# A change to a kernel

A Trainium2 kernel in raw Bass. Each change is traced through the code before it is run; then its result is given, and at the end why.

## The inputs

From the reference program:

~~~python
D_MODEL = 2048
BATCH = 1
SEQ = 256
DEPTH = 1
MEM_LEN = 256
MIX_W = D_MODEL
LRU_W = MIX_W // 4
LRU_BLOCKS = 4
LRU_CONV = 4
LRU_C = 8.0
ML_W = 3 * MIX_W // 8
ML_HEADS = 4
ML_DH = ML_W // ML_HEADS
ML_QKV_BLOCK = 4
ML_CONV = 4
ML_CHUNK = 128
MO_W = MIX_W - LRU_W - ML_W
MO_HEADS = 6
MO_DH = MO_W // MO_HEADS
MOBA_BLOCK = 256
MOBA_TOPK = 3
MOBA_Q_CHUNK = 16
XA_HEADS = 4
XA_DH = 128
XA_W = XA_HEADS * XA_DH
RMS_EPS = 1e-6
LN_EPS = 1e-5
NEG_INF = -1e30
SPLIT_SIZES = (LRU_W, LRU_W, ML_W, ML_W, ML_W, ML_HEADS, ML_HEADS, MO_W, MO_W, MO_W, MO_W)
IN_COLS = sum(SPLIT_SIZES)
SPLIT_POINTS = tuple(int(v) for v in np.cumsum(SPLIT_SIZES)[:-1])
DEPTH_2 = 2
GRID_W = 64
CTX_LEN = 256
N_MIXERS = 2
N_POOL_LAYERS = (DEPTH_2 + N_MIXERS - 1) // N_MIXERS
N_MLA_LAYERS = DEPTH_2 // N_MIXERS
POOL_WIDTH = D_MODEL
POOL_GROUPS = 4
POOL_GROUP_DIM = POOL_WIDTH // POOL_GROUPS
POOL_WINDOWS = (2, 4, 8, 16)
MLA_HEADS = 16
Q_LORA_RANK = 512
KV_LORA_RANK = 512
Q_BLOCK = 128
def setup_inputs(seed=0):
    out = dict(first_inputs(seed))
    for name, value in second_inputs(seed + 1).items():
        if name != "x":
            out[name + "_2"] = value
    return out
def setup_inputs(seed=0):
    import zlib
    import numpy as np
    out = dict(_drawn_inputs(seed))
    spreads = {}
    factors = {'mix_norm_g': 2.87,
     'lru_ba': 8.0,
     'lru_bx': 8.0,
     'ml_conv_b': 5.031,
     'ml_bi': 64.0,
     'ml_norm_g': 7.864,
     'xa_norm_g': 8.0,
     'mem_norm_g': 8.0,
     'ada_b_2': 3.274,
     'pool_b_grp_2': 8.0,
     'mla_q_norm_2': 3.429}
    for name, (base, spread) in spreads.items():
        noise = np.random.default_rng([zlib.crc32(name.encode()), seed]).standard_normal(out[name].shape)
        drawn = base * np.exp(spread * noise) if base else spread * noise
        out[name] = jnp.asarray(drawn.astype(out[name].dtype))
    for name, factor in factors.items():
        out[name] = (out[name] * factor).astype(out[name].dtype)
    return out
~~~

## The kernel

This version passes the check below. Parts that the changes do not touch are left out, as marked.

~~~python
from contextlib import ExitStack
import numpy as np
import concourse.bass as bass
from concourse import mybir
F32 = mybir.dt.float32
F32R = mybir.dt.float32r
ACT = mybir.ActivationFunctionType
ALU = mybir.AluOpType
AX = mybir.AxisListType
P = 128
T = 256
D = 2048
KD = D // P
GW = 512
KC = 4
# ... lines 16 to 31 left out
        self.src = src
# ... lines 33 to 60 left out
def vectors(a):
    v = lambda ap: ap.rearrange("(k p) -> k p", p=P)
    m = lambda ap: ap.rearrange("j (k p) -> (j k) p", p=P)
    return [
        ("mem_g", v(a["mem_norm_g"][0]), 16), ("mix_g", v(a["mix_norm_g"][0]), 16),
# ... lines 66 to 78 left out
XAK, XAV = 32, 36
MQ, MK, MV, MZ = 40, 46, 52, 58
CT0 = 16
# ... lines 82 to 86 left out
class Steps:
    def __init__(self, sem, order):
        self.sem, self.order, self.done = sem, {key: n + 1 for n, key in enumerate(order)}, 0
        self.chain = None
    def inc(self, ins, *key):
        self.done += 1
        assert self.order[key] == self.done, (key, self.order[key], self.done)
        ins.then_inc(self.sem, 1)
        if self.chain:
            self.chain.wait_ge(self.sem, self.done)
    def wait(self, eng, *key):
        eng.wait_ge(self.sem, self.order[key])
def build(nc, a, out):
# ... lines 100 to 103 left out
    kv = Product("kv", wkv, 4, 2, 4, 1, "copy1", half=1, dest=XAK, banks=5)
# ... lines 105 to 107 left out
    mixo = Product("mixo", w_out, 4, 4, 4, 1, "add1", half=1, dest=0, banks=5)
# ... lines 109 to 112 left out
    pgate = [Product(f"pgate{g}", pw_in, 4, 1, 4, 2, "gate2", dest=("y", 4 * g), col0=D + g * GW, banks=6) for g in range(4)]
# ... lines 114 to 127 left out
    products = [kv, win_a, win_b, win_c, mixo, xq, xo] + pool_chain + [cq, mg01, ckv, kr, mg23]
    for j in range(8):
        products += [uq[j], ukv[j]]
    products += [mo]
    plan(products)
# ... lines 133 to 140 stand in the diff
        for key in keys + [(p.name, i, j) for i in range(p.groups) for j in range(p.chunks)]:
            n = 1 if key in keys else SPARSE[p].get(key[1:], 0) if p in SPARSE else ada.get(p, 0)
            UNITS[key] = list(range(unit, unit + n))
            unit += n
# ... lines 145 to 148 left out
    with ctx:
        def sb(name, shape, dt=F32):
            return ctx.enter_context(nc.sbuf_tensor(name, shape, dt))
        def sem(name):
            return ctx.enter_context(nc.semaphore(name))
        all_steps = []
        def steps(name, order):
            st = Steps(sem(name), order)
            all_steps.append((name, st))
            return st
        BIG = sb("big", [P, NB, T])
        XS = sb("operand", [P, KD, 2, 2 * T], F32R)
# ... lines 161 to 168 left out
        PV = sb("vectors", [P, 4 * P])
        V, place, at = {}, {}, 0
        for name, _, n in VEC:
            if at % P + n > P:
                at += P - at % P
            V[name], place[name] = PV[:, at:at + n], at
# ... lines 175 to 177 left out
        MODS = sb("modulations", [P, 6, KD])
# ... lines 179 to 182 left out
        ones = sb("ones", [P, P])
        RST = sb("rstd", [P, T])
        small = sb("small", [P, 64])
        EPS = small[:, 60:61]
        EPSLN = small[:, 61:62]
        EPSSQ = small[:, 62:63]
        PB = [ctx.enter_context(nc.psum_tensor(f"bank{i}", [P, 512], F32)) for i in range(8)]
        raw_ready = [[sem(f"raw_ready{n}{h}") for h in range(2)] for n in range(2)]
        hi_ready, lo_ready, chunk_done, tile_done = sem("hi_ready"), sem("lo_ready"), sem("chunk_done"), sem("tile_done")
        dve_freed, act_freed = sem("bank_freed_dve"), sem("bank_freed_act")
        gate_ready, resid = sem("gate_ready"), sem("residual_step")
        ada_loaded = [sem("ada_loaded0"), sem("ada_loaded1")]
        ada_summed, rows_moved, rows_turned = sem("ada_summed"), sem("ada_rows_moved"), sem("ada_rows_turned")
        rows_added = sem("ada_last_rows_added")
        ada_link = sem("ada_link")
        freed = {"dve": dve_freed, "act": act_freed}
        consts_in, vec_in = [sem(f"consts_in{n}") for n in range(3)], [sem("vec_in_act"), sem("vec_in_pool")]
        tok_in = [[sem(f"tok_in{q}{n}") for n in range(4)] for q in range(3)]
        tr_done, tr_free = sem("transposed"), sem("transpose_moved")
        hf_ready, xh_ready, xs_ready = sem("normed"), sem("operand_high"), sem("operand_ready")
        out_done, md = sem("out_done"), sem("modulation_step")
# ... lines 204 to 238 left out
        def act_high(act, p, i, j):
            c = p.chunk0 + p.chunks * i + j
            slot = c % 2
            for h in range(2):
                act.wait_ge(raw_ready[slot][h], 16 * (c // 2 + 1))
                if c >= 2:
                    act.wait_ge(chunk_done, 2 * (c - 2) + h + 1)
                ks = slice(2 * h, 2 * h + 2)
                for view in packed(p):
                    ins = nc.scalar.activation(view(HI[:, slot, ks, :], False), view(RAW[:, slot, ks, :], True), ACT.Copy)
                ins.then_inc(hi_ready, 1)
        def dve_low(dve, p, i, j):
            c = p.chunk0 + p.chunks * i + j
            slot = c % 2
            for h in range(2):
                dve.wait_ge(hi_ready, 2 * c + h + 1)
                ks = slice(2 * h, 2 * h + 2)
                for view in packed(p):
                    ins = nc.vector.tensor_sub(view(LO[:, slot, ks, :], False), view(RAW[:, slot, ks, :], True),
                                               view(HI[:, slot, ks, :], False).bitcast(F32))
                ins.then_inc(lo_ready, 1)
# ... lines 260 to 284 left out
        def act_evac(act, p, i, only=None):
            for n in range(p.tiles) if only is None else [only]:
                if p.kind == "copy1":
                    wait_tile(act, p, i, n)
                    nc.scalar.activation(dest_ap(p, i, n), PB[p.bank[i, n]][:, 0:T], ACT.Copy).then_inc(act_freed, 1)
                elif p.kind == "copy2":
# ... lines 291 to 298 left out
                    nc.scalar.activation(d, src, ACT.Copy).then_inc(act_freed, 1)
                elif p.kind == "grp":
# ... lines 301 to 304 left out
                    nc.scalar.activation(dest_ap(p, i, n), PB[p.bank[i, n]][:, :], ACT.Identity,
                                         bias=PBS[:, k:k + 1], scale=V["pool_s"][:, k:k + 1]).then_inc(act_freed, 1)
                elif p.kind == "gain2":
                    wait_tile(act, p, i, n)
                    k, d, bank = 4 * i + n, dest_ap(p, i, n), PB[p.bank[i, n]]
                    if k == 0:
                        act.wait_ge(md, GATES0)
                    for q in range(2):
                        nc.scalar.activation(d[:, q * T:(q + 1) * T], bank[:, q * T:(q + 1) * T], ACT.Copy,
                                             scale=MODS[:, 4 + q, k:k + 1])
                    if k >= 3:
                        po_dve.wait(act, "s", k - 2)
                    nc.scalar.activation(ACC2 if k == 0 else SQ2[k % 2], bank[:, :], ACT.Square).then_inc(act_freed, 1)
                elif p.kind == "gain1":
                    wait_tile(act, p, i, n)
                    k, bank = 4 * i + n, PB[p.bank[i, n]]
                    if k == 0:
                        act.wait_ge(md, GATES1)
# ... lines 323 to 325 left out
                    nc.scalar.activation(ACC1 if k == 0 else SQ1[k % 4], bank[:, 0:T], ACT.Square).then_inc(act_freed, 1)
# ... lines 327 to 336 left out
        def dve_evac(dve, p, i, only=None):
            for n in range(p.tiles) if only is None else [only]:
# ... lines 339 to 345 left out
                elif p.kind == "root1":
                    wait_tile(dve, p, i, n)
                    nc.vector.tensor_tensor(d, PB[p.bank[i, n]][:, 0:T], RST[:, :], ALU.mult).then_inc(dve_freed, 1)
# ... lines 349 to 368 left out
        def dve_ada(dve, p, i, j):
            for u in UNITS[p.name, i, j]:
                dve_unit(dve, u)
        def pe_ada(pe, b):
            pe.wait_ge(ada_link, 32 * (b + 1))
            if b in (16, 24):
                pe.wait_ge(rows_moved, 1 if b == 16 else 2)
            layer, m = divmod(b, 24)
            for v in range(2):
                r = 24 * v + m
                if b < 40:
                    ins = pe.matmul(PB[4][0:48, 256 * layer:256 * layer + 256], PICK[:, 47 - r:95 - r], ACC[:, v, :],
                                    start=m == 0 and v == 0, stop=m in (23, 15) and v == 1, skip_group_check=True)
                else:
                    ins = pe.matmul(PB[3][0:48, 0:256], PICK[:, 47 - r:95 - r], ACC[:, v, :], start=v == 0, stop=v == 1)
            ins.then_inc(ada_summed, 1)
# ... lines 385 to 388 left out
        def act_rows(act, turn, layer, slabs):
            act.wait_ge(ada_summed, slabs)
            nc.scalar.activation(ROWS[turn], PB[4][0:48, 256 * layer:256 * layer + 256], ACT.Copy).then_inc(rows_moved, 1)
# ... lines 392 to 399 left out
        def pe_rows(pe, turn):
            if turn < 3:
                pe.wait_ge(rows_moved, turn + 1)
            else:
                pe.wait_ge(rows_added, 8)
            for n in range(2):
                ins = pe.transpose(PB[TURN_BANK[turn]][:, 48 * n:48 * n + 48],
                                   (ROWS[turn] if turn < 3 else LAST_ROWS)[:, n * P:(n + 1) * P], ident[0:48, 0:48])
            ins.then_inc(rows_turned, 1)
        def pe_block(pe, p, i, j, n, k):
            slot = (p.chunk0 + p.chunks * i + j) % 2
            bank = PB[p.bank[i, n]]
            kk = p.korder[j] * KC + k
# ... lines 413 to 491 left out
        def dve_product(dve, p):
            for i in range(p.groups):
                for j in range(p.chunks):
                    if unprimed(p, i, j):
                        dve_low(dve, p, i, j)
                    dve_ada(dve, p, i, j)
# ... lines 498 to 504 left out
        XDEST = {0: CT0, 1: 0, 2: CT0}
# ... lines 506 to 512 left out
        def pe_turn(pe, q, kk):
            n, banks = 8 * q + kk, TURNED_BANK[q]
            pe.wait_ge(tok_in[q][kk // 2], 16)
            if n >= len(banks):
                pe.wait_ge(tr_free, n - len(banks) + 1)
            for s in range(4):
                k, h = 2 * kk + s // 2, s % 2
                ins = pe.transpose(PB[banks[kk % len(banks)]][:, s * P:(s + 1) * P], tok(q)[:, h, k * P:(k + 1) * P], ident[:, :])
            ins.then_inc(tr_done, 1)
        def act_turn(act, q, kk):
            banks = TURNED_BANK[q]
            act.wait_ge(tr_done, 8 * q + kk + 1)
            d = BIG[:, XDEST[q] + 2 * kk:XDEST[q] + 2 * kk + 2, :].rearrange("p k t -> p (k t)")
            nc.scalar.activation(d, PB[banks[kk % len(banks)]][:, :], ACT.Copy).then_inc(tr_free, 1)
# ... lines 527 to 531 left out
        def hf_tile(n, k):
            return BIG[:, n.get("work", HF0) + k % 4, :]
        def act_norm_high(act, n, first=0, last=None):
            for k in range(first, n["nk"] if last is None else last):
                act.wait_ge(hf_ready, n["hf0"] + k + 1)
                if n["shift"] is None:
                    nc.scalar.activation(n["dst"](k, 0), hf_tile(n, k), ACT.Copy).then_inc(xh_ready, 1)
                else:
                    nc.scalar.activation(n["dst"](k, 0), hf_tile(n, k), ACT.Identity, bias=n["shift"](k)).then_inc(xh_ready, 1)
        def dve_operand(dve, n, first, last):
            def low(k):
                dve.wait_ge(xh_ready, n["xh0"] + k + 1)
                hf, hi, lo = hf_tile(n, k), n["dst"](k, 0).bitcast(F32), n["dst"](k, 1)
                if n["shift"] is None:
                    nc.vector.tensor_sub(lo, hf, hi).then_inc(xs_ready, 1)
                else:
                    nc.vector.scalar_tensor_tensor(lo, hf, n["shift"](k), hi, ALU.add, ALU.subtract).then_inc(xs_ready, 1)
            for k in range(first, last):
                if k >= 4:
                    dve.wait_ge(xs_ready, n["xs0"] + k - 3)
                nc.vector.scalar_tensor_tensor(hf_tile(n, k), src_tiles(n, k), n["gain"](k), n["rst"],
                                               ALU.mult, ALU.mult).then_inc(hf_ready, 1)
                if k > first:
                    low(k - 1)
            low(last - 1)
        xs_dst = lambda half: (lambda k, part: XS[:, k, part, half * T:(half + 1) * T])
        ps_dst = lambda half: (lambda k, part: PS[:, k, part, half * T:(half + 1) * T])
        vcol = lambda name: (lambda k: V[name][:, k:k + 1])
        mod = lambda r: (lambda k: MODS[:, r, k:k + 1])
        norms = {
            "pre0c": dict(src=(CT0, 1), nk=16, gain=mod(1), shift=mod(3), dst=xs_dst(1), work=56),
            "pre0": dict(src=(0, 1), nk=16, gain=mod(0), shift=mod(2), dst=xs_dst(0)),
            "pre1": dict(src=(0, 1), nk=16, gain=mod(0), shift=mod(2), dst=xs_dst(0)),
            "pre1c": dict(src=(CT0, 1), nk=16, gain=mod(1), shift=mod(3), dst=xs_dst(1)),
            "ckv": dict(src=(40, 2), nk=4, gain=vcol("kv_g"), shift=None, dst=ps_dst(0)),
            "ckvc": dict(src=(41, 2), nk=4, gain=vcol("kv_g"), shift=None, dst=ps_dst(1)),
            "cq": dict(src=(32, 2), nk=4, gain=vcol("q_g"), shift=None, dst=xs_dst(1)),
        }
        hf = 0
        for n in norms.values():
            n.update(hf0=hf, xh0=hf, xs0=hf)
            hf += n["nk"]
        RX, RY, RXC, RKV, RQ = tile(68), BIG[:, 76:78, :].rearrange("p a t -> p (a t)"), tile(76), \
            BIG[:, 20:22, :].rearrange("p a t -> p (a t)"), tile(22)
        own = {"pre0c": tile(76), "pre1": RX, "pre1c": RXC, "ckv": RKV[:, 0:T], "ckvc": RKV[:, T:2 * T], "cq": RQ}
# ... lines 577 to 583 stand in the diff
            for name, src, n in VEC[0:12] if part == 0 else VEC[12:24]:
                b, r = place[name] // P, place[name] % P
                eng.dma_start(VROW[r:r + n, b * P:(b + 1) * P], src).then_inc(vec_in[part], 16)
        def dve_setup(dve):
            setup.inc(nc.vector.memset(VROW, 0.0), "rows")
            setup.inc(nc.vector.memset(ones[:, :], 1.0), "ones")
            setup.inc(nc.vector.memset(EPS, RMS_EPS), "eps")
            setup.inc(nc.vector.memset(EPSLN, LN_EPS), "epsln")
            setup.inc(nc.vector.memset(EPSSQ, RMS_EPS * RMS_EPS), "epssq")
            setup.inc(nc.vector.memset(PICK[:, :], 0.0), "pick0")
# ... lines 594 to 606 stand in the diff
        def pe_front(pe):
            pe.wait_ge(consts_in[0], 16)
            for kk in range(8):
                pe_turn(pe, 0, kk)
            pe.wait_ge(vec_in[0], 16 * 12)
            pe.wait_ge(vec_in[1], 16 * 12)
            for b in range(4):
                ins = pe.transpose(PB[7][:, b * P:(b + 1) * P], VROW[:, b * P:(b + 1) * P], ident[:, :])
# ... lines 615 to 646 stand in the diff
                act_turn(act, 0, kk)
                if kk % 2:
                    q = kk // 2
                    if q >= 2:
# ... lines 651 to 713 stand in the diff
            act_product(act, win_a, former=kv, last=False)
            act_product(act, win_b, former=win_a)
        def dve_front(dve):
# ... lines 717 to 725 stand in the diff
                front_act.wait(dve, "h" + key, q)
                x, half = (four_of(CT0, q), 1) if key == "m" else (HFX[q % 2], 0)
                st.inc(v.tensor_sub(operand_of(half, q, 1), x, operand_of(half, q, 0).bitcast(F32)), "l" + key, q)
            front_act.wait(dve, "rm")
            st.inc(v.reciprocal(RST[:, :], RST[:, :]), "rm")
# ... lines 731 to 733 left out
            dve_low(dve, kv, 0, 1)
# ... lines 735 to 738 left out
            dve_low(dve, kv, 0, 2)
            low("m", 3)
            dve.wait_ge(sc_act, 2)
            setup.inc(v.tensor_tensor(SC[:, :, :], SC[:, :, :], PV[:, CCOL:CCOL + 32].rearrange("p (v k) -> p v k", v=2),
                                      ALU.mult), "silu")
            assert place["c"] == CCOL and place["c_ctx"] == CCOL + 16
            setup.wait(dve, "silu")
# ... lines 746 to 769 stand in the diff
            sp_turn(sp, 0, a["mem"][0])
            sp_turn(sp, 1, a["x"][0])
            sp_product(sp, kv)
            sp_product(sp, win_a)
            sp_product(sp, win_b)
        ends = {"pe": sem("stage_end_pe"), "act": sem("stage_end_act"), "dve": sem("stage_end_dve")}
# ... lines 776 to 805 left out
        mw_in = sem("ml_w_in")
        SEL = BIG[0:4, 16:18, :].rearrange("p a t -> p (a t)")
        gb = small[:, 56:58]
        CCOL = 32
        sp4, spt, spz, spz2 = small[:, 0:4], small[:, 4:8], small[:, 8:12], small[:, 12:16]
# ... lines 811 to 814 left out
        gb_in = sem("gate_bias_in")
# ... lines 816 to 823 left out
        def dve_conv(dve, st, src, dst, w, b, taps, key):
            st.inc(nc.vector.tensor_scalar(dst, src, w(3), b, ALU.mult, ALU.add), "c3", key)
            for j in (2, 1, 0):
                s = 3 - j
                st.wait(dve, f"c{j + 1}", key)
                st.inc(nc.vector.scalar_tensor_tensor(dst[:, s:T], src[:, 0:T - s], w(j), dst[:, s:T], ALU.mult, ALU.add),
                       f"c{j}", key)
        def dve_lru(dve):
            v = nc.vector
            for b in range(4):
                dve_conv(dve, lru_dve, tile(LX + b), xc(b), lambda j: V["lru_conv_w"][:, 4 * j + b:4 * j + b + 1],
                         V["lru_conv_b"][:, b:b + 1], 4, b)
# ... lines 836 to 891 left out
        split_hi, split_lo = sem("split_high"), sem("split_low")
# ... lines 893 to 898 left out
        def act_split(act, name, k, src, dst):
            nc.scalar.activation(dst, src, ACT.Copy).then_inc(split_hi, 1)
        def dve_split(dve, name, k, src, dst, hi):
            dve.wait_ge(split_hi, splits[name] + k + 1)
            nc.vector.tensor_sub(dst, src, hi.bitcast(F32)).then_inc(split_lo, 1)
# ... lines 904 to 909 left out
        fg_in, sel_in, lw_in = sem("forget_rows_in"), sem("sel_in"), sem("lru_w_in")
# ... lines 911 to 1185 left out
        dist_in = sem("distances_in")
        class Attn:
            def __init__(self, name, heads, q, k, v, biased, outs, gates):
# ... lines 1189 to 1195 left out
                self.dve = steps(name + "_dve", ([("z", h) for h in range(heads)] if gates else []) +
                                 ([("l", 0)] if biased else []) + [("mx", 0), ("nm", 0)] +
                                 [x for h in range(heads) for x in [("rs", h), ("nr", h, 0), ("nr", h, 1)] +
                                  ((([("l", h + 1)] if biased else []) + [("mx", h + 1), ("nm", h + 1)]) if h + 1 < heads else [])
# ... lines 1200 to 1207 left out
        AST = small[:, 46:56]
        def out_operand(A, h, part):
            return XS[:, 10 + h, part, T:2 * T] if A.gates else PS[:, h, part, 0:T]
        def pe_attn(pe, A):
# ... lines 1212 to 1226 left out
            for h in range(A.heads):
# ... lines 1228 to 1238 left out
                if h:
                    A.dve.wait(pe, "o", h - 1)
                for kt in range(2):
                    ins = pe.matmul(PB[7][:, 0:T], tile(A.v + h)[:, kt * P:(kt + 1) * P], A.PT(h)[:, kt, :],
# ... lines 1243 to 1249 stand in the diff
                for h in range(A.heads):
                    A.act.inc(s(tile(16 + h), tile(A.outs + h), ACT.Sigmoid), "z", h)
            for h in range(A.heads):
                A.pe.wait(act, "v", h)
                A.act.inc(s(tile(A.v + h), PB[6 + h % 2][:, 0:T], ACT.Copy), "v", h)
            for h in range(A.heads):
                if h == 1:
                    prime(act, "moba" if A.gates else "cross", act_high)
                m = AST[:, 4 * (h % 2):4 * (h % 2) + 4]
                A.dve.wait(act, "nm", h)
                for qt in range(2):
                    src = A.L(h)[:, qt, :] if A.biased else PB[5][:, qt * T:(qt + 1) * T]
                    A.act.inc(s(A.L(h)[:, qt, :], src, ACT.Exp, bias=m[:, qt:qt + 1], scale=scale_o,
# ... lines 1263 to 1266 left out
                A.act.inc(s(A.PT(h).rearrange("p a t -> p (a t)"), PB[6][:, :], ACT.Copy), "pt", h)
                if not A.gates:
                    act_norm_high(act, norms["pre0c"], 8 + 2 * h, 10 + 2 * h)
# ... lines 1270 to 1272 left out
        def dve_attn(dve, A):
# ... lines 1274 to 1281 left out
            def maxima(h):
# ... lines 1283 to 1291 left out
                st.inc(v.tensor_scalar(m[:, 0:2], m[:, 0:2], -scale_o, None, ALU.mult), "nm", h)
            maxima(0)
            for h in range(A.heads):
                if h == 1:
                    prime(dve, "moba" if A.gates else "cross", dve_low)
# ... lines 1297 to 1305 left out
                if not A.gates:
                    dve_operand(dve, norms["pre0c"], 8 + 2 * h, 10 + 2 * h)
# ... lines 1308 to 1315 left out
        quarter = four_of
        MODS0, GATES0, MODS1, GATES1 = 8, 12, 18, 22
        def dve_mods(dve, l, turn):
            v = nc.vector
            dve.wait_ge(rows_turned, turn + 1)
            two = lambda ap: ap.rearrange("p (b n) -> p b n", n=2)
            for w in range(2):
                v.tensor_tensor(two(MODS[:, 2 + w, :]), turned(turn)[:, w, 0:8, :], two(V[f"ada_b{l}"][:, 0:16]), ALU.add).then_inc(md, 1)
                v.tensor_tensor(two(MODS[:, w, :]), turned(turn)[:, w, 8:16, :], two(V[f"ada_b{l}"][:, 16:32]), ALU.add).then_inc(md, 1)
                mdc[0] += 2
                dve.wait_ge(md, mdc[0])
                v.scalar_tensor_tensor(MODS[:, w, :], MODS[:, w, :], 1.0, V[f"pre{l}"], ALU.add, ALU.mult).then_inc(md, 1)
                mdc[0] += 1
        GFS = MODS[:, 4, :]
        def dve_final_gains(dve):
            v = nc.vector
            dve.wait_ge(md, mdc[0])
            v.tensor_tensor(MODS[:, 0, :], MODS[:, 0, :], V["final_g"], ALU.mult).then_inc(md, 1)
            v.tensor_tensor(GFS, V["final_g"], V["final_g"], ALU.mult).then_inc(md, 1)
            mdc[0] += 2
        def dve_gates(dve, l, turn):
# ... lines 1337 to 1339 left out
            for w in range(2):
                v.tensor_tensor(two(MODS[:, 4 + w, :]), turned(turn)[:, w, 16:24, :], two(V[f"ada_b{l}"][:, 32:48]), ALU.add).then_inc(md, 1)
                mdc[0] += 1
                dve.wait_ge(md, mdc[0])
                v.tensor_tensor(MODS[:, 4 + w, :], MODS[:, 4 + w, :], V[f"post{l}"], ALU.mult).then_inc(md, 1)
                mdc[0] += 1
        mix_act = steps("mixo_act_steps", [x for k in range(16) for x in (("h", k), ("s", k))])
        ctx_act = steps("ctx_act_steps", [("s", q) for q in range(4)] + [("r",), ("gf",)])
        root_act = steps("cross_root", [("r",)])
        mix_dve = steps("mixo_dve_steps", [("l", k) for k in range(16)])
        ctx_dve = steps("ctx_dve_steps", [("r",), ("rx",)])
# ... lines 1351 to 1357 stand in the diff
                    mix_act.wait(pe, "s", 4 * i + n)
                    ins = pe.matmul(PB[5][:, 0:T], ones[:, :], SQM[n], start=i == 0 and n == 0, stop=i == 3 and n == 3)
                mix_pe.inc(ins, "s", i)
# ... lines 1361 to 1387 stand in the diff
            s = nc.scalar.activation
            def operand(i):
                for n in range(4):
                    k = 4 * i + n
                    act.wait_ge(dve_freed, mixo.free0 + k + 1)
                    mix_act.inc(s(XS[:, k, 0, 0:T], tile(k), ACT.Copy, scale=V["xa_g"][:, k:k + 1]), "h", k)
                    if n == 0 and i:
                        mix_pe.wait(act, "s", i - 1)
                    mix_act.inc(s(SQM[n], tile(k), ACT.Square), "s", k)
            sp_turn(act, 2, a["ctx_2"][0])
            for i in range(4):
                for j in range(4):
# ... lines 1400 to 1419 stand in the diff
                act_high(act, xq, 0, j)
# ... lines 1421 to 1431 stand in the diff
            v = nc.vector
            def operand(i):
                for n in range(4):
                    k = 4 * i + n
                    mix_act.wait(dve, "h", k)
                    mix_dve.inc(v.scalar_tensor_tensor(XS[:, k, 1, 0:T], tile(k), V["xa_g"][:, k:k + 1],
                                                       XS[:, k, 0, 0:T].bitcast(F32), ALU.mult, ALU.subtract), "l", k)
            for i in range(4):
# ... lines 1440 to 1448 stand in the diff
                        operand(i - 1)
                    dve_ada(dve, mixo, i, j)
            for j in range(4):
                dve_low(dve, xq, 0, j)
# ... lines 1453 to 1464 stand in the diff
            dve_evac(dve, xq, 0)
        xo_act = steps("xo_act_steps", [("s", k) for k in range(16)] + [("r",)] + [("x", q) for q in range(4)] + [("r1",)])
        xo_pe = steps("xo_pe", [("s", i) for i in range(4)] + [("r1",)])
        xo_dve = steps("xo_dve_steps", [("r",)] + [("x", q) for q in range(1, 4)] + [("r1",)] + [("x1", k) for k in range(16)])
        def pe_xo(pe):
            def sums(i):
                for n in range(4):
                    xo_act.wait(pe, "s", 4 * i + n)
                    ins = pe.matmul(PB[5][:, 0:T], ones[:, :], SQM[n], start=i == 0 and n == 0, stop=i == 3 and n == 3)
                xo_pe.inc(ins, "s", i)
            for i in range(4):
                pe_chunk(pe, xo, i, 0, slab_after(xo, i, 0))
                if i >= 2:
                    sums(i - 2)
            sums(2)
            sums(3)
            pe_pools(pe)
        def act_xo(act):
            def squares(i):
                for n in range(4):
# ... lines 1485 to 1488 left out
                    xo_act.inc(nc.scalar.activation(SQM[n], tile(k), ACT.Square, scale=GFS[:, k:k + 1]), "s", k)
            act.dma_start(EDGE, a["pool_edges"].to_broadcast([P, 4, 16])).then_inc(edges_in, 16)
            for i in range(4):
                if unprimed(xo, i, 0):
                    act_high(act, xo, i, 0)
                if i:
                    squares(i - 1)
            act_high(act, pu[3], 0, 0)
            squares(3)
            xo_pe.wait(act, "s", 3)
            xo_act.inc(nc.scalar.activation(RST[:, :], PB[5][:, 0:T], ACT.Sqrt, bias=EPSSQ, scale=1.0 / D), "r")
            act_norm_high(act, norms["pre0"], 0, 4)
            act_pools(act)
        def dve_xo(dve):
            for i in range(4):
                if unprimed(xo, i, 0):
                    dve_low(dve, xo, i, 0)
                if i:
                    dve_evac(dve, xo, i - 1)
                dve_ada(dve, xo, i, 0)
            dve_low(dve, pu[3], 0, 0)
            dve_evac(dve, xo, 3)
            xo_act.wait(dve, "r")
            xo_dve.inc(nc.vector.reciprocal(RST[:, :], RST[:, :]), "r")
            xo_dve.wait(dve, "r")
            dve_operand(dve, norms["pre0"], 0, 4)
# ... lines 1515 to 1521 left out
        PBS = small[:, 0:16]
        edges_in = sem("edge_factors_in")
# ... lines 1524 to 1699 left out
        def pe_pools(pe):
            for p in pool_chain:
# ... lines 1702 to 1706 left out
                if p is pu[3]:
                    ready = lambda e, j: e.wait_ge(xs_ready, norms["pre0"]["xs0"] + 4 * j + 4)
# ... lines 1709 to 1734 left out
        def act_latents(act):
# ... lines 1736 to 1782 left out
            for i in range(2):
                for j in range(4):
# ... lines 1785 to 1791 left out
                    if i == 1 and j == 0:
                        act_evac(act, mg23, 0)
                        post_pe.wait(act, "kv")
# ... lines 1795 to 1801 left out
        def dve_latents(dve):
# ... lines 1803 to 1814 left out
            post_act.wait(dve, "rx")
# ... lines 1816 to 1860 left out
        def pe_latents(pe):
            xs = lambda n, k: pe.wait_ge(xs_ready, norms[n]["xs0"] + k)
            def sums(bank, src, c0=0):
                for k in range(4):
                    ins = pe.matmul(PB[bank][:, c0:c0 + T], ones[:, :], BIG[:, src + k, :], start=k == 0, stop=k == 3,
                                    skip_group_check=True)
                return ins
# ... lines 1868 to 1910 left out
        rope_in = sem("rope_in")
# ... lines 1912 to 1930 left out
        def dve_rope(dve, x, names, key):
# ... lines 1932 to 1934 left out
            st.wait(dve, names[1], *key)
# ... lines 1936 to 1940 left out
        before = lambda j, u, n: divmod(4 * j + u - n, 4)
# ... lines 1942 to 2019 left out
        def act_pairs(act):
            s = nc.scalar.activation
            def exponentials(a, u):
                m = AST[:, 2 * (u % 2):2 * (u % 2) + 2]
                la_dve.wait(act, "nm", a, u)
# ... lines 2025 to 2083 left out
                st.inc(v.tensor_scalar(m[:, 0:1], m[:, 0:1], -mla_scale, None, ALU.mult), "nm", a, u)
# ... lines 2085 to 2153 left out
        out_t, out_c = sem("out_turned"), sem("out_copied")
# ... lines 2155 to 2160 left out
        def act_mo(act):
# ... lines 2162 to 2170 left out
            for n in range(8):
                k4, h = n // 2, n % 2
                act.wait_ge(out_t, n + 1)
                nc.scalar.activation(OUTT[:, h, 512 * k4:512 * (k4 + 1)], PB[6 + n % 2][:, :], ACT.Copy).then_inc(out_c, 1)
# ... lines 2175 to 2193 left out
        def pe_mo(pe):
            pe_rows(pe, 3)
            pe_product(pe, mo)
            pe.wait_ge(md, GATES1)
# ... lines 2198 to 2268 left out
        def _(dve):
# ... lines 2270 to 2276 left out
            stages_ = dict(front=dve_front, lru=lru, mgates=dve_mgates, mproj=dve_mproj, mheads=dve_mheads,
                           mfinish=dve_mfinish, win_c=lambda e: dve_product(e, win_c), moba=lambda e: dve_attn(e, mo_att),
                           mixo=dve_mixo, cross=lambda e: dve_attn(e, xa_att), xo=dve_xo, latents=dve_latents, pairs=dve_pairs,
# ... lines 2280 to 2328 left out
~~~

## The check

Each version is built for the chip and then run in the instruction-level simulator with its race detector on. The run must end, and the outputs must be finite and agree with the reference within bounds. A version can fail by a data race, a semaphore race, a deadlock, NaN or inf, wrong values, a read of memory that it has not written, or a refusal by the build. The simulator fills memory that was never written with NaN and refuses most reads of bytes that still belong to an earlier tile. The race detector takes semaphore waits and drains, with what follows from them, as order. Queue order serves between TensorE's matmuls and transposes, except in the row-tile case below; on another engine it does not order a compute instruction's write after an earlier compute instruction's read, whatever the distance. It also counts as data races, when nothing orders them, two engines on one PSUM bank and 32-partition quadrant, reads included; two matmuls from different row tiles of one tiling mode into one bank and quadrant; and two Pool instructions in which different Q7 cores both read or both write the same 16 partitions, the cores being counted from each operand's start partition. A wait on an engine's compute instruction covers its earlier compute instructions. Most reads of SBUF or PSUM bytes last written under another tensor's name are refused, padding included.

## Change 1, to the kernel above

~~~diff
--- before.py
+++ after.py
@@ -133,8 +133,8 @@
     ada = {win_a: 1, win_c: 1, xo: 1, po: 2}
     ada.update({p: 1 for p in pu})
     ada.update({p: 2 for p in pg + pgate + uq + ukv})
-    SPARSE = {kv: {(0, 2): 1, (0, 3): 1, (1, 0): 2, (1, 1): 1, (1, 2): 1, (1, 3): 2},
-              mixo: {(i, j): 1 for i in range(4) for j in (2, 3)}}
+    SPARSE = {kv: {(0, 2): 1, (0, 3): 1, (1, 0): 1, (1, 1): 1},
+              mixo: {(i, j): 1 for i in range(4) for j in (1, 2, 3)}}
     UNITS, unit = {}, 0
     for p in products:
         keys = [("moba", 0, h) for h in range(4)] if p is mixo else []
@@ -577,7 +577,7 @@
         for name, n in norms.items():
             n["rst"] = own.get(name, RST[:, :])
         setup = steps("setup_dve", [("rows",), ("ones",), ("eps",), ("epsln",), ("epssq",), ("pick0",), ("pick1",), ("silu",)])
-        sc_act, vec_turned, pv_ready = sem("silu_c_sigmoid"), sem("vectors_turned"), sem("vectors_ready")
+        sc_act, vec_turned = sem("silu_c_sigmoid"), sem("vectors_turned")
         CONSTS = ((ident, "ident"), (blockmask, "blockmask"), (mlmask, "mlmask"))
         def load_vectors(eng, part):
             setup.wait(eng, "rows")
@@ -594,13 +594,14 @@
             setup.wait(dve, "pick0")
             setup.inc(nc.vector.memset(PICK[:, 47:48], 1.0), "pick1")
         front_pe = steps("front_pe", [("m", q) for q in range(4)] + [("x", q) for q in range(4)])
-        front_act = steps("front_act", [("m", q) for q in range(4)] + [("gm", q) for q in range(4)] + [("rm",)]
-                          + [("hm", q) for q in range(4)] + [("x", q) for q in range(4)] + [("gx", 0), ("gx", 1), ("rx",),
-                          ("hx", 0), ("hx", 1), ("gx", 2), ("hx", 2), ("gx", 3), ("hx", 3)])
-        front_dve = steps("front_dve", [("rm",), ("nm", 0), ("nm", 1), ("lm", 0), ("lm", 1), ("nm", 2), ("nm", 3), ("lm", 2),
-                          ("lm", 3), ("rx",), ("nx", 0), ("nx", 1), ("lx", 0), ("lx", 1), ("nx", 2), ("lx", 2), ("nx", 3),
-                          ("lx", 3)])
-        SQF = [BIG[:, 64:68, :], BIG[:, 68:72, :]]
+        root_table = sem("root_table")
+        front_act = steps("front_act_steps", [("m", q) for q in range(4)] + [("rm",)] + [("hm", q) for q in range(4)]
+                          + [("x", q) for q in range(4)] + [("gx", 0), ("gx", 1), ("rx",), ("hx", 0), ("hx", 1), ("gx", 2),
+                          ("gx", 3), ("hx", 2), ("hx", 3)])
+        front_dve = steps("front_dve_steps", [("pv",)] + [("gm", q) for q in range(4)] + [("rm",), ("nm", 0), ("nm", 1),
+                          ("lm", 0), ("lm", 1), ("nm", 2), ("nm", 3), ("lm", 2), ("lm", 3), ("rx",), ("nx", 0), ("nx", 1),
+                          ("lx", 0), ("lx", 1), ("nx", 2), ("lx", 2), ("nx", 3), ("lx", 3)])
+        SQF = [BIG[:, 64:68, :], BIG[:, 68:72, :], BIG[:, 40:44, :], BIG[:, 44:48, :]]
         HFX = [BIG[:, 72:76, :], BIG[:, 68:72, :]]
         four_of = lambda t0, q: BIG[:, t0 + 4 * q:t0 + 4 * q + 4, :]
         operand_of = lambda half, q, part: XS[:, 4 * q:4 * q + 4, part, half * T:(half + 1) * T]
@@ -615,32 +616,34 @@
             ins.then_inc(vec_turned, 1)
             def sums(key, q):
                 front_act.wait(pe, key, q)
-                if key == "x" and q == 0:
-                    pe.wait_ge(tr_free, 16)
                 for k in range(4):
-                    ins = pe.matmul(PB[0 if key == "m" else 5][:, 0:T], ones[:, :], SQF[q % 2][:, k, :], start=q == 0 and k == 0,
-                                    stop=q == 3 and k == 3)
+                    ins = pe.matmul(PB[0 if key == "m" else 5][:, 0:T], ones[:, :], SQF[q % 2 if key == "m" else q][:, k, :],
+                                    start=q == 0 and k == 0, stop=q == 3 and k == 3)
                 front_pe.inc(ins, key, q)
             setup.wait(pe, "ones")
             for q in range(4):
                 sums("m", q)
-            pe.wait_ge(pv_ready, 1)
+            for kk in range(8):
+                pe_turn(pe, 1, kk)
+            front_dve.wait(pe, "pv")
             for i in range(2):
                 for j in range(4):
                     if i == 0:
                         front_dve.wait(pe, "lm", j)
                     pe_chunk(pe, kv, i, j, slab_after(kv, i, j))
                     if (i, j) in ((0, 0), (0, 1)):
-                        for kk in range(4):
-                            pe_turn(pe, 1, 4 * j + kk)
-                    if (i, j) in ((0, 2), (0, 3), (1, 0), (1, 1)):
-                        sums("x", 4 * i + j - 2)
+                        if j == 0:
+                            pe.wait_ge(tr_free, 16)
+                        sums("x", 2 * j)
+                        sums("x", 2 * j + 1)
             pe_product(pe, win_a, lambda e, j: front_dve.wait(e, "lx", j))
             pe_product(pe, win_b)
         def act_front(act):
             s = nc.scalar.activation
             act.dma_start(ident[:, :], a["ident"]).then_inc(consts_in[0], 16)
             load_vectors(act, 0)
+            setup.wait(act, "eps")
+            s(small[:, 63:64], EPS, ACT.Sqrt).then_inc(root_table, 1)
             for n in (1, 2):
                 act.dma_start(CONSTS[n][0][:, :], a[CONSTS[n][1]]).then_inc(consts_in[n], 16)
             for kk in range(8):
@@ -651,63 +654,51 @@
                         front_pe.wait(act, "m", q - 2)
                     act.wait_ge(tr_free, kk + 1)
                     front_act.inc(s(SQF[q % 2], four_of(CT0, q), ACT.Square), "m", q)
-            act.wait_ge(vec_turned, 1)
-            s(PV[:, :], PB[7][:, :], ACT.Copy).then_inc(pv_ready, 1)
-            act.wait_ge(pv_ready, 1)
-            def gains(dst, src, name, q):
-                for k in range(4):
-                    ins = s(dst[:, k, :], BIG[:, src + 4 * q + k, :], ACT.Copy, scale=V[name][:, 4 * q + k:4 * q + k + 1])
-                return ins
             act_high(act, kv, 0, 0)
-            for q in range(4):
-                front_act.inc(gains(four_of(CT0, q), CT0, "mem_g", q), "gm", q)
             front_pe.wait(act, "m", 3)
-            setup.wait(act, "eps")
             front_act.inc(s(RST[:, :], PB[0][:, 0:T], ACT.Sqrt, bias=EPS, scale=1.0 / D), "rm")
+            for kk in range(2):
+                act_turn(act, 1, kk)
             for q in range(4):
                 front_dve.wait(act, "nm", q)
                 front_act.inc(s(operand_of(1, q, 0), four_of(CT0, q), ACT.Copy), "hm", q)
                 if q == 0:
                     act_high(act, kv, 0, 1)
+                for kk in ((2, 3), (4, 5), (6, 7), ())[q]:
+                    act_turn(act, 1, kk)
+            front_dve.wait(act, "pv")
             for v, name in enumerate(("c", "c_ctx")):
                 s(SC[:, v, :], V[name], ACT.Sigmoid).then_inc(sc_act, 1)
-            def square(q):
-                if q >= 2:
-                    front_pe.wait(act, "x", q - 2)
+            for q in range(4):
                 act.wait_ge(tr_free, 8 + 2 * q + 2)
-                front_act.inc(s(SQF[q % 2], four_of(0, q), ACT.Square), "x", q)
+                front_act.inc(s(SQF[q], four_of(0, q), ACT.Square), "x", q)
             def gained(q):
+                if q == 1:
+                    front_pe.wait(act, "x", 3)
                 if q >= 2:
                     front_dve.wait(act, "lx", q - 2)
-                front_act.inc(gains(HFX[q % 2], 0, "mix_g", q), "gx", q)
+                for k in range(4):
+                    ins = s(HFX[q % 2][:, k, :], tile(4 * q + k), ACT.Copy, scale=V["mix_g"][:, 4 * q + k:4 * q + k + 1])
+                front_act.inc(ins, "gx", q)
             def high(q):
                 front_dve.wait(act, "nx", q)
                 front_act.inc(s(operand_of(0, q, 0), HFX[q % 2], ACT.Copy), "hx", q)
-            for kk in range(4):
-                act_turn(act, 1, kk)
             act_high(act, kv, 0, 2)
-            for kk in range(4, 8):
-                act_turn(act, 1, kk)
-            square(0)
+            gained(0)
             act_high(act, kv, 0, 3)
-            square(1)
+            gained(1)
+            front_act.inc(s(RST[:, :], PB[5][:, 0:T], ACT.Sqrt, bias=EPS, scale=1.0 / D), "rx")
             act_high(act, kv, 1, 0)
             act_evac(act, kv, 0)
-            square(2)
-            square(3)
-            gained(0)
-            act_high(act, kv, 1, 1)
-            front_pe.wait(act, "x", 3)
-            gained(1)
-            front_act.inc(s(RST[:, :], PB[5][:, 0:T], ACT.Sqrt, bias=EPS, scale=1.0 / D), "rx")
-            act_high(act, kv, 1, 2)
             high(0)
             high(1)
+            act_high(act, kv, 1, 1)
+            gained(2)
+            gained(3)
+            act_high(act, kv, 1, 2)
+            high(2)
+            high(3)
             act_high(act, kv, 1, 3)
-            gained(2)
-            high(2)
-            gained(3)
-            high(3)
             front_dve.wait(act, "lm", 3)
             act.dma_start(LW[:, 0:4], a["lru_wa"][0].rearrange("g i o -> i g o")).then_inc(lw_in, 16)
             act.dma_start(LW[:, 4:8], a["lru_wx"][0].rearrange("g i o -> i g o")).then_inc(lw_in, 16)
@@ -717,9 +708,21 @@
             v, st = nc.vector, front_dve
             four = RST[:, :].unsqueeze(1).to_broadcast([P, 4, T])
             dve_setup(dve)
+            dve.wait_ge(vec_turned, 1)
+            st.inc(v.tensor_copy(PV[:, :], PB[7][:, :]), "pv")
+            st.wait(dve, "pv")
+            for q in range(4):
+                front_act.wait(dve, "m", q)
+                for k in range(4 * q, 4 * q + 4):
+                    ins = v.tensor_scalar(tile(CT0 + k), tile(CT0 + k), V["mem_g"][:, k:k + 1], None, ALU.mult)
+                st.inc(ins, "gm", q)
             dve_low(dve, kv, 0, 0)
             def normed(key, q):
-                front_act.wait(dve, "g" + key, q)
+                if key == "x":
+                    front_act.wait(dve, "gx", q)
+                    st.wait(dve, "rx")
+                else:
+                    st.wait(dve, "rm")
                 x = four_of(CT0, q) if key == "m" else HFX[q % 2]
                 st.inc(v.tensor_tensor(x, x, four, ALU.mult), "n" + key, q)
             def low(key, q):
@@ -746,24 +749,22 @@
             dve_ada(dve, kv, 0, 2)
             dve_low(dve, kv, 0, 3)
             dve_ada(dve, kv, 0, 3)
-            dve_low(dve, kv, 1, 0)
-            dve_ada(dve, kv, 1, 0)
-            dve_low(dve, kv, 1, 1)
-            dve_ada(dve, kv, 1, 1)
             front_act.wait(dve, "rx")
             st.inc(v.reciprocal(RST[:, :], RST[:, :]), "rx")
-            dve_low(dve, kv, 1, 2)
+            dve_low(dve, kv, 1, 0)
             normed("x", 0)
             normed("x", 1)
             low("x", 0)
-            dve_ada(dve, kv, 1, 2)
+            dve_ada(dve, kv, 1, 0)
+            dve_low(dve, kv, 1, 1)
             low("x", 1)
-            dve_low(dve, kv, 1, 3)
+            dve_ada(dve, kv, 1, 1)
+            dve_low(dve, kv, 1, 2)
             normed("x", 2)
             low("x", 2)
             normed("x", 3)
             low("x", 3)
-            dve_ada(dve, kv, 1, 3)
+            dve_low(dve, kv, 1, 3)
             dve_product(dve, win_a)
             dve_product(dve, win_b)
         def sp_front(sp):
@@ -1243,7 +1244,7 @@
                                     start=kt == 0, stop=kt == 1)
                 A.pe.inc(ins, "o", h)
             if A.gates:
-                pe_ada(pe, 14)
+                pe_ada(pe, 13)
         def act_attn(act, A):
             s = nc.scalar.activation
             if A.gates:
@@ -1351,7 +1352,7 @@
         mix_pe = steps("mixo_pe", [("s", i) for i in range(4)])
         ctx_pe = steps("ctx_pe", [("s", q) for q in range(4)])
         SQM = [tile(64 + n) for n in range(4)]
-        SQK = [BIG[:, 48:52, :], BIG[:, 52:56, :]]
+        SQK = [BIG[:, 48 + 4 * q:52 + 4 * q, :] for q in range(4)]
         def pe_mixo(pe):
             def sums(i):
                 for n in range(4):
@@ -1361,27 +1362,25 @@
             def context(q):
                 ctx_act.wait(pe, "s", q)
                 for k in range(4):
-                    ins = pe.matmul(PB[6][:, 0:T], ones[:, :], SQK[q % 2][:, k, :], start=q == 0 and k == 0,
+                    ins = pe.matmul(PB[6][:, 0:T], ones[:, :], SQK[q][:, k, :], start=q == 0 and k == 0,
                                     stop=q == 3 and k == 3)
                 ctx_pe.inc(ins, "s", q)
             for i in range(4):
                 for j in range(4):
                     c = 4 * i + j
-                    if c == 9:
-                        pe.wait_ge(tr_free, 24)
-                        pe_rows(pe, 0)
-                    if c == 10:
-                        pe.wait_ge(md, MODS0 - 2)
                     pe_chunk(pe, mixo, i, j, slab_after(mixo, i, j))
                     if 1 <= c <= 8:
                         pe_turn(pe, 2, c - 1)
-                    if 10 <= c <= 13:
-                        context(c - 10)
+                    if c >= 12:
+                        context(c - 12)
                     if i and j == 2:
                         sums(i - 1)
             for j in range(4):
                 mix_dve.wait(pe, "l", 4 * j + 3)
                 pe_chunk(pe, xq, 0, j)
+                if j == 0:
+                    ctx_act.wait(pe, "r")
+                    pe_rows(pe, 0)
                 if j == 2:
                     sums(3)
         def act_mixo(act):
@@ -1400,20 +1399,14 @@
                     c = 4 * i + j
                     if unprimed(mixo, i, j):
                         act_high(act, mixo, i, j)
-                    if c == 9:
+                    if c == 15:
                         act_rows(act, 0, 0, 16)
-                    if 1 <= c <= 8:
-                        act_turn(act, 2, c - 1)
-                    if 9 <= c <= 12:
-                        q = c - 9
-                        if q >= 2:
-                            ctx_pe.wait(act, "s", q - 2)
-                        ctx_act.inc(s(SQK[q % 2], quarter(CT0, q), ACT.Square), "s", q)
-                    if c == 14:
-                        ctx_pe.wait(act, "s", 3)
-                        ctx_act.inc(s(RXC, PB[6][:, 0:T], ACT.Sqrt, bias=EPS, scale=1.0 / D), "r")
-                        act.wait_ge(md, MODS0)
-                        ctx_act.inc(s(GFS, GFS, ACT.Sqrt, bias=EPS), "gf")
+                    if 3 <= c <= 10:
+                        act_turn(act, 2, c - 3)
+                    if 11 <= c <= 14:
+                        q = c - 11
+                        act.wait_ge(tr_free, 24)
+                        ctx_act.inc(s(SQK[q], quarter(CT0, q), ACT.Square), "s", q)
                     if i and j == 1:
                         operand(i - 1)
             for j in range(4):
@@ -1421,11 +1414,15 @@
                 if j == 0:
                     operand(3)
                 if j == 1:
+                    ctx_pe.wait(act, "s", 3)
+                    ctx_act.inc(s(RXC, PB[6][:, 0:T], ACT.Sqrt, bias=EPS, scale=1.0 / D), "r")
+                if j == 2:
                     act.wait_ge(chunk_done, 2 * (mixo.chunk0 + 16))
                     act_norm_high(act, norms["pre0c"], 0, 4)
-                if j == 2:
+                if j == 3:
                     act_norm_high(act, norms["pre0c"], 4, 8)
-                if j == 3:
+                    act.wait_ge(md, MODS0)
+                    ctx_act.inc(s(GFS, GFS, ACT.Sqrt, bias=EPS), "gf")
                     mix_pe.wait(act, "s", 3)
                     root_act.inc(s(RST[:, :], PB[5][:, 0:T], ACT.Sqrt, bias=EPS, scale=1.0 / D), "r")
         def dve_mixo(dve):
@@ -1440,9 +1437,6 @@
                 for j in range(4):
                     if unprimed(mixo, i, j):
                         dve_low(dve, mixo, i, j)
-                    if (i, j) == (2, 2):
-                        dve_mods(dve, 0, 0)
-                        dve_final_gains(dve)
                     if i and j == 0:
                         dve_evac(dve, mixo, i - 1)
                     if i and j == 1:
@@ -1453,12 +1447,15 @@
                 if j == 0:
                     dve_evac(dve, mixo, 3)
                     operand(3)
+                if j == 1:
                     ctx_act.wait(dve, "r")
                     ctx_dve.inc(v.reciprocal(RXC, RXC), "r")
-                if j == 1:
+                    dve_mods(dve, 0, 0)
+                    dve_final_gains(dve)
+                if j >= 2:
                     ctx_dve.wait(dve, "r")
-                if j in (1, 2):
-                    dve_operand(dve, norms["pre0c"], 4 * j - 4, 4 * j)
+                    dve.wait_ge(md, MODS0)
+                    dve_operand(dve, norms["pre0c"], 4 * j - 8, 4 * j - 4)
             root_act.wait(dve, "r")
             ctx_dve.inc(v.reciprocal(RST[:, :], RST[:, :]), "rx")
             ctx_dve.wait(dve, "rx")
~~~

### Trace

1. The hunks in order.
 - `SPARSE`: ada units in kv go from 8 to 4, in mixo from 8 to 12.
 - Semaphores: `pv_ready` goes and `root_table` comes. The front steps are renamed and reordered, and `SQF` gains BIG 40:44 and 44:48.
 - `pe_front`: x turns move before kv; `sums("x")` follow chunks (0,0) and (0,1).
 - `act_front`: a Sqrt into small[:,63:64]; the PV copy and mem gains leave ACT; the order is new.
 - `dve_front`: the PV copy from PB[7] and the `gm` gains arrive; waits on `rm` and `rx` are explicit.
 - moba: `pe_ada` 14 becomes 13.
 - mixo: `SQK` has four buffers (BIG 48:64). Turns, context sums, rows, mods and pre0c move later, on PB[6], PB[4], RXC and MODS.

2. Ada count. A shift of 4 units moves the moba slab by one, so a slab is 4 units. Old: slab 14 ends at unit 60, so 48 units lie in win_a and win_c (8+48+4). New: 4+48+4 = 56, and the last slab is 13, as written. Mixo then adds 12, giving 68 as before (60+8). From xo on nothing shifts.

3. Rows against slabs. The mixo units fall at c = 1,2,3,5,6,7,9,10,11,13,14,15. Slab 14 ends at c=5, slab 15 at c=10, slab 16 at c=15. `act_rows(act, 0, 0, 16)` at ACT c=15 waits for 16 slabs, met by the PE around c=10. `pe_ada` for b=16 waits `rows_moved` 1. Can this be a cycle? ACT at c=15 needs only chunk 13 for `act_high`, so no. The PB[4] read is fenced on both sides.

4. PV. PE transposes into PB[7] and increments `vec_turned`; DVE waits, copies, and increments "pv". PE runs `pe_turn(pe, 1, kk)` before `front_dve.wait(pe, "pv")`. Could a turn bank be 7? `TURNED_BANK` is left out. Bank 4 holds ada and bank 5 the x sums, which wait for `tr_free` 16. The printed lines do not show a turn on bank 7. The kv banks are opened only after "pv". This stays a small unknown.

5. PB[0]. ACT reads it for `rm`; kv may write it after "lm" 0, and DVE reached lm 0 after waiting on `rm`. Closed. Do the turns start too early on banks still holding mem turns? PE has waited for front_act "m" 3, issued after ACT waited `tr_free` 8. Closed.

6. The new step names end in `_steps`, and `inc` waits only if `chain` is set. How chains are set is left out, so every same-engine dependency is tested as if unchained.
 - DVE: `gm` reads PV after `st.wait(dve, "pv")`. The in-place write of CT0 tiles follows the ACT "m" wait. `normed("m")` waits "rm", which stands after gm 3, so it covers gm.
 - `low("m", q)` waits "hm" q, and ACT had waited "nm" q, so the DVE write is ordered through ACT.
 - The `rx` reciprocal follows ACT's rx write. ACT had waited nm 3, which orders the old RST reads. `normed("x")` waits "rx".
 - ACT: the squares of x wait `tr_free` 8+2q+2 (10, 12, 14, 16), their own turns. `gained` reads the same tiles later.

7. Buffers in the front. x 0 and x 1 reuse 64:72 after front_pe "m" 3. HFX[1] is 68:72, the same as SQF[1]; `gained(1)` waits front_pe "x" 3, which covers the PE reads and the ACT square. gx 2 overwrites HFX[0] after "lx" 0, and DVE had waited hx 0, so ACT's own read is covered too. gx 3 likewise with lx 1. SQF[2] and SQF[3] at 40:48 are written after all x turns were waited on by `tr_done`. The kv outputs lie at 32:40, and win products come later in PE order than x 3. Closed.

8. Order of steps. ACT: m, rm, hm×4, x×4, gx0, gx1, rx, hx0, hx1, gx2, gx3, hx2, hx3, equal to the list. The assertion in `inc` holds.

9. Deadlock in the front. Suppose two turn banks: PE turn kk=7 (n=15) needs `tr_free` 14, ACT's turn 5, in the loop trip q=1 after "nm" 1, which needs no PE chunk. `act_high(kv,0,2)` needs chunk 0; chunk 0 needs pv, lm 0 and the turns. PE then needs x 0 and x 1, squared before that `act_high`. `act_high(kv,0,3)` needs chunk 1, whose inputs exist. `gained(1)` needs x 3, issued right after chunk 1. DVE waits rx after `dve_low(0,3)`, whose high part precedes rx on ACT. `act_high(1,0)` needs chunk 2; `act_evac` needs chunk 3, fed by lm 3 and `dve_low(0,3)`. `low("x",0)` then gets hx 0. gained(2) and gained(3) come after `act_high(1,1)`, so DVE reaches lx 1. high(3) needs nx 3 after lx 2, which needs hx 2. No cycle.

10. The Sqrt on small[:,63:64] reads EPS after `setup.wait(act, "eps")`. Printed names use 60, 61 and 62, so the column is new. `root_table` is never waited on, and it replaces `pv_ready`, so the semaphore total is unchanged. `pv` is copied by VectorE from PSUM in 4-byte fp32, with one PSUM input. Legal.

11. Mixo turns. PE turn kk follows chunk kk+1; ACT turn kk is at c=kk+3. With a single bank, PE turn kk needs ACT turn kk-1 at c=kk+2, whose `act_high` needs chunk kk only. `operand(i-1)` at ACT c=4i+1 needs the DVE evacuation of group i-1, after chunk 4i-1, already done by then. `sums(i-1)` at PE c=4i+2 first passes turn 4i+1 (where kk is under 8), served at ACT c=4i+3, after that operand. No cycle.

12. Context. ACT squares at c=11..14 after `tr_free` 24, PE sums at c=12..15 on PB[6]. The turns are all evacuated by then, through the same wait. SQK 56:64 is new: if the ctx tokens lay there, `tr_free` 24 implies PE read them. The pre0c work tiles 56..59 overlap SQK[2]; DVE waits ctx "r", which ACT issued after ctx_pe "s" 3. Closed.

13. Rows on the way to mods. PE after xq chunk 0 waits ctx "r" (ACT at j=1 after `act_high(xq,0,1)`, needing mixo chunk 15). Then rows are turned, and DVE at j=1 waits `rows_turned`. ACT j=0 `operand(3)` needs DVE's evac at j=0, available. No cycle. PE's removed wait `MODS0 - 2` protected PB[6] from an early overwrite. The next user is cross attention after xq chunk 3; that chunk needs `dve_low(xq,0,3)`, which DVE issues after `dve_mods`. This orders the PB[6] reads. Where `ROWS[0]` and `TURN_BANK` lie is left out.

14. pre0c. `4*j-8` gives 0..4 at j=2 and 4..8 at j=3, matching ACT's trips. DVE waits md 8 (6+2) and "r". The XS half 1 high parts wait mixo chunk 15, and the low parts wait `xh_ready`. `GFS` sqrt follows md 8, and ctx order r, gf holds. ctx_dve r, rx holds too. Cross still starts at 8.

15. Weighing. No step reaches a failure. The riskiest access is the reuse of PB[6] by cross attention with the PE's md wait removed, closed by `dve_low(dve, xq, 0, 3)` standing after `dve_mods(dve, 0, 0)`. What remains is the placement of `TURNED_BANK` and `ROWS`, not printed; a clash there would be a race. The forecast is a pass.

Verdict before the run: it passes the check (chance of passing: 82 in 100).

### Result

The version passed the check. It also gave the right result on a Trainium2 chip.

## Why change 1 passed

A near version deadlocked:

~~~text
DeadlockException: Deadlock detected!
simulate(): machine quiescent with 13 timeline(s) still parked — deadlock:
  Core 0: PE waits for DVE, DVE waits for PE.
  Core 0: PE is stuck at I-14599 (Matmult, kernel.py:380): ada_link (Sem118) is 448 and must be >= 480. DVE I-6567 (TensorScalarPtr, kernel.py:362) would add 1, but comes 4 instructions after I-6561, where DVE is stuck; 1087 more instructions would add to it.
  Core 0: DVE is stuck at I-6561 (EventSemaphore, just before kernel.py:257): stage_end_pe (Sem150) is 7 and must be >= 8. PE I-14601 (Drain, just before kernel.py:421) would add 1, but comes 2 instructions after I-14599, where PE is stuck; 5 more instructions would add to it.
[cut]
~~~

From that version to this one:

~~~diff
--- before.py
+++ after.py
@@ -560,5 +560,5 @@
         mod = lambda r: (lambda k: MODS[:, r, k:k + 1])
         norms = {
-            "pre0c": dict(src=(CT0, 1), nk=16, gain=mod(1), shift=mod(3), dst=xs_dst(1), work=40),
+            "pre0c": dict(src=(CT0, 1), nk=16, gain=mod(1), shift=mod(3), dst=xs_dst(1), work=56),
             "pre0": dict(src=(0, 1), nk=16, gain=mod(0), shift=mod(2), dst=xs_dst(0)),
             "pre1": dict(src=(0, 1), nk=16, gain=mod(0), shift=mod(2), dst=xs_dst(0)),
@@ -1245,5 +1245,5 @@
                 A.pe.inc(ins, "o", h)
             if A.gates:
-                pe_ada(pe, 14)
+                pe_ada(pe, 13)
         def act_attn(act, A):
             s = nc.scalar.activation
~~~

The easiest break was the slab count at the end of the moba stage. `pe_ada` waits `32 * (b + 1)` on `ada_link`. The new `SPARSE` cuts kv from 8 units to 4 and gives the four to mixo, which goes from 8 to 12. At the end of moba one slab fewer therefore exists: slabs 0 to 13, so `ada_link` can reach 14 × 32 = 448. `pe_ada(pe, 13)` waits for exactly 448.

The near version kept `pe_ada(pe, 14)`, which needs 480. Its message shows PE stuck at 448 against 480. The next DVE increments belong after the stage end, where DVE waits for `stage_end_pe` 8. PE would give that only after the stuck matmul. Neither can move, and the one-digit hunk removes the cycle.

The rule comes from the code and the message: a wait at a stage's end may ask only for increments issued before the other engine's stage wait. The other hunk, `work=40` to `work=56`, plays no part in this message; its effect alone was not run.

Later slabs fit too. Mixo units at c = 1, 2, 3, 5 complete slab 14, and 6, 7, 9, 10 complete slab 15. `act_rows(act, 0, 0, 16)` at c = 15 therefore waits for 16 slabs that exist.

The trace in hindsight. Step 2 decided it: 4 + 48 + 4 = 56 units make 14 slabs, the last numbered 13. Its four units per slab and the 48 were worked back from the constant 14, since the unit code and group counts are not printed; the near run's 448 confirms the 14 slabs. Steps 4, 5 and 9 rested on the left-out `TURNED_BANK` (step 9 supposed two banks), and step 13 on the unseen `TURN_BANK` and place of `ROWS`. The pass settles, for the checker, that no turn clashes with the PV copy from PB[7] or with the root read of PB[0], and that the rows do not clash.

To carry over. When background units move between products, recount the units finished at every fixed wait, above all one at a stage's end where the engine that increments next waits for the stage to close.
